# A change to a kernel

A Trainium2 kernel in raw Bass. Each change is traced through the code before it is run; then its result is given, and at the end why.

## The inputs

From the reference program:

~~~python
D_MODEL = 1024
BATCH = 1
SEQ = 512
DEPTH = 2
CHUNK = 64
Q_BLOCK = 128
A_HEADS = 8
A_HEAD_DIM = 64
A_WIDTH = A_HEADS * A_HEAD_DIM
IDX_HEADS = 8
IDX_DIM = 64
TOPK_MAX = 256
B_HEADS = 8
B_Q_LORA = 384
B_KV_LORA = 256
B_NOPE = 64
B_ROPE = 32
B_QK = B_NOPE + B_ROPE
B_V = 64
B_WIDTH = B_HEADS * B_V
ROPE_BASE = 10000.0
REL_BUCKETS = 32
REL_MAX_DIST = 128
D_FF = 2816
CONV_W = 3
EPS = 1e-6
IN_SIZES = (A_WIDTH, A_WIDTH, A_WIDTH,
            IDX_HEADS * IDX_DIM, IDX_DIM, IDX_HEADS,
            B_Q_LORA, B_KV_LORA, B_ROPE,
            D_MODEL, D_MODEL)
IN_COLS = 3 * A_WIDTH + IDX_HEADS * IDX_DIM + IDX_DIM + IDX_HEADS + B_Q_LORA + B_KV_LORA + B_ROPE + 2 * D_MODEL
DEPTH_2 = 1
HEAD_DIM = 64
DIL_PATTERNS = ((128, 1), (512, 4), (2048, 16))
DIL_BLOCK = 128
B_KV_HEADS = 2
B_GROUP = B_HEADS // B_KV_HEADS
CMP_LEN = 32
CMP_STRIDE = 16
CMP_HIDDEN = 128
SEL_BLOCK = 64
SEL_TOPN = 16
SEL_Q_CHUNK = 64
CMP_OVERLAP = (1.0, 2.0, 2.0, 2.0, 1.0)
WIN_LEN = 512
def setup_inputs(seed=0):
    out = dict(first_inputs(seed))
    for name, value in second_inputs(seed + 1).items():
        if name != "x":
            out[name + "_2"] = value
    return out
def setup_inputs(seed=0):
    import zlib
    import numpy as np
    out = dict(_drawn_inputs(seed))
    spreads = {}
    factors = {'rel_bias': 4.186,
     'norm_mix': 2.941,
     'a_q_norm': 8.0,
     'a_k_norm': 8.0,
     'b_cq_norm': 8.0,
     'b_ckv_norm': 8.0,
     'b_q_norm': 8.0,
     'b_k_norm': 8.0,
     'b_gate': 8.0,
     'conv_b': 4.359,
     'norm1_g_2': 8.0,
     'rel_bias_2': 5.532,
     'cmp_k_b1_2': 23.528,
     'cmp_v_b1_2': 64.0,
     'norm2_g_2': 4.819,
     'norm_f_g_2': 7.439}
    for name, (base, spread) in spreads.items():
        noise = np.random.default_rng([zlib.crc32(name.encode()), seed]).standard_normal(out[name].shape)
        drawn = base * np.exp(spread * noise) if base else spread * noise
        out[name] = jnp.asarray(drawn.astype(out[name].dtype))
    for name, factor in factors.items():
        out[name] = (out[name] * factor).astype(out[name].dtype)
    return out
~~~

## The kernel

This version passes the check below. Parts that the changes do not touch are left out, as marked.

~~~python
from contextlib import ExitStack
import numpy as np
import concourse.bass as bass
from concourse import mybir
F32 = mybir.dt.float32
F32R = mybir.dt.float32r
ALU = mybir.AluOpType
ACT = mybir.ActivationFunctionType
P = 128
S = 512
D = 1024
DC = D // P
LAYERS = 2
HEADS = 8
HD = 64
TOPK = 128
QL, KVL = 384, 256
QLC, KVLC = QL // P, KVL // P
QK, ROPE = 96, 32
FF = 2816
FC = FF // P
QB = S // P
NCMP = S // 16 - 1
# ... lines 24 to 26 left out
XPARTS = 4
BIG = 1e30
TAKEN, CLOSED = -3e38, -2e38
WT = 8
RING = 4
SPLIT = 2
HALVES = ((0, 12), (12, 10))
ARENA = 62
WIN = 2 * P * 2 + P
# ... lines 36 to 55 left out
C_ID = 0
# ... lines 57 to 59 left out
C_BOTH = C_QUAD + 34
C_VALID = C_BOTH + 34
# ... lines 62 to 64 left out
C_SIN = C_COS + S
C_CMP = C_SIN + S
C_N = C_CMP + QB * 32
# ... lines 68 to 76 stand in the diff
BESIDE_INDEX = [("cq", 0), ("cq", 1), ("cq", 2), ("ckv", 0), ("ckv", 1), ("qa", 0), ("qa", 1), ("qa", 2), ("qa", 3)]
INDEX_COUNT = (4, 4, 2, 2, 2, 2, 2, 3, 3)
# ... lines 79 to 93 left out
def plan_first():
# ... lines 95 to 104 left out
    for j in range(DC):
        projections, gates = [(("pb", j), "v"), (("pa", j), "v")], [(("gb", j), "a"), (("ga", j), "a")]
        t += gates + projections if j else projections + gates
    t += [(("out", j), "v") for j in range(DC)]
    for part, (first, n) in enumerate(HALVES):
        t += [(("up", j), "v") for j in range(2 * first, 2 * (first + n))]
        t += [(("down", part, j), "v") for j in range(DC)]
    return t
def plan_second():
# ... lines 114 to 120 stand in the diff
    for part, (first, n) in enumerate(HALVES):
        for j in range(first, first + n):
            t += [(("gate", j), "a"), (("upp", j), "v")]
        t += [(("down", part, j), "v") for j in range(DC)]
# ... lines 125 to 137 stand in the diff
MIX, FFN = 0, 1
class Norms:
# ... lines 140 to 166 left out
        self.tiles = len(tiles)
        self.count = count
        self.turns = len(items)
# ... lines 170 to 183 left out
    def wait_done(self, eng, L, key):
        eng.wait_ge(self.tile_done, L * self.tiles + self.index[key] + 1)
    def wait_taken(self, eng, L, key):
        who, c = self.release[self.index[key]]
        eng.wait_ge(self.taken[who], L * self.count[who] + c)
def cols(ap, first, n=1):
    return ap[:, first:first + n]
def two_blocks_kernel(nc, x_t, stream, w1, w2, par1, par2, consts, rows32, rows8, tables, spread, out_t, rows, scratch):
    with ExitStack() as ctx:
        def sb(name, shape, dt=F32):
            return ctx.enter_context(nc.sbuf_tensor(name, shape, dt))
        def sem(name):
            return ctx.enter_context(nc.semaphore(name))
# ... lines 197 to 200 left out
        cst = sb("cst", [P, C_N])
# ... lines 202 to 208 left out
        work = sb("work", [P, 6, S])
        small = sb("small", [P, 128])
# ... lines 211 to 216 left out
        turn = [ctx.enter_context(nc.psum_tensor(f"turned{i}", [P, S], F32)) for i in range(2)]
        stat = [ctx.enter_context(nc.psum_tensor(f"stat{i}", [P, S], F32)) for i in range(2)]
        def chunks(first, n):
            return arena[:, first:first + n, :]
        def parts(hi, lo, step=1):
            def at(k, cols=slice(0, S), rows=slice(0, P)):
# ... lines 223 to 226 left out
        h_mix = parts(24, 54)
        qn, qr, kn, kr = chunks(16, 4), chunks(20, 2), chunks(32, 4), chunks(22, 2)
        turned1 = chunks(54, 2 * SLOTS)
        strips = chunks(24, 8)
# ... lines 231 to 235 left out
        sel = chunks(50, 3)
# ... lines 237 to 244 left out
        aq, ak, av, bq = chunks(0, 4), chunks(4, 4), chunks(8, 4), chunks(12, 4)
        blocks_hi, blocks_lo = (arena_r[:, c:c + 4, :].rearrange("p c (k m) -> p (c k) m", m=P) for c in (32, 36))
# ... lines 247 to 253 stand in the diff
        strips_b = chunks(32, 8)
        y_2 = parts(lambda k: 12 + k if k < 4 else k, lambda k: 54 + k if k < 4 else k - 4)
# ... lines 256 to 260 left out
        ident = cols(cst, C_ID, P)
# ... lines 262 to 266 left out
        negmax, rsum, rinv = small[:, 32:40], small[:, 40:48], small[:, 48:56]
        top8 = small[:, 56:64]
        A = Section(sem, "one_", LAYERS, plan_first(), ITEMS_1)
        B = Section(sem, "two_", 1, plan_second(), ITEMS_2)
        norms = Norms(sem)
        landed = [sem(f"weights_landed{i}") for i in range(RING)]
# ... lines 273 to 284 left out
        strips_last_in = sem("strips_last_in")
# ... lines 286 to 300 left out
        hidden_done = sem("hidden_done")
        hidden_copied = sem("hidden_copied")
# ... lines 303 to 308 stand in the diff
        row_square = sem("row_square")
        row_used = sem("row_used")
# ... lines 311 to 331 left out
        gelu_done = sem("gelu_done")
        gates_ready = sem("gates_ready")
# ... lines 334 to 340 left out
        def prob(n, width):
            n %= PROBS
            return work[:, n, 0:width] if n < 6 else sq[:, n - 6, 0:width]
        def block_bank(n):
            return (turn + stat)[n]
        def latent_bank(name, k):
            return (stat[1] if k % 2 == 0 else turn[1 if name == "cq" else 0])[:, :]
        def plain(eng):
            eng.sem_inc(waited, 1)
# ... lines 350 to 381 left out
        def _(pe):
            state = {"block": 0, "begin": False}
            def matmul(out, lhs, rhs, start, stop, **kw):
                for n, (l, r) in enumerate(((lhs[1], rhs[0]), (lhs[0], rhs[1]), (lhs[0], rhs[0]))):
                    ins = pe.matmul(out, l, r, start=start and n == 0, stop=stop and n == 2, **kw)
                    if state["begin"]:
                        ins.then_inc(weights_begun, 1)
                        state["begin"] = False
                return ins
            def stage(sec, L, tiles, base):
                def weight(i=None, per=0, wide=1):
                    b = state["block"]
                    state["block"] += wide
                    n, at = b // WT, slice(b % WT * P, (b % WT + wide) * P)
                    if b % WT == 0:
                        value = L * tiles + (base + n + 1)
                        if i is not None:
                            value = value + i * per
                        pe.wait_ge(weights_split, value)
                        state["begin"] = True
                    return w_hi[:, n % SPLIT, at], w_lo[:, n % SPLIT, at]
# ... lines 403 to 408 left out
                def linear(key, rhs, nk, m=P, ready=None, signal=h_ready, after={}):
                    ps = bank(key)
                    for k in range(nk):
                        w = weight()
                        if ready is not None:
                            pe.wait_ge(signal, ready + (k + 1))
                        ins = matmul(ps[0:m, :], (w[0][:, 0:m], w[1][:, 0:m]), rhs(k), start=(k == 0), stop=(k == nk - 1))
                        if k == nk - 1:
                            ins.then_inc(sec.tile_done, 1)
                        if k in after:
                            after[k]()
# ... lines 420 to 474 left out
                def spread_rows(key, norm):
# ... lines 476 to 483 left out
                    for rows, start in ((rows_hi, True), (rows_lo, False)):
                        g = slice(64 * c, 64 * c + 64) if kind in ("qr", "kr") else slice(32 * c, 32 * c + 4)
                        at = dict(ka=P, kn=P, qr=2 * P, kr=3 * P).get(kind, 0)
                        ins = pe.matmul(out[:, :], spread_r[g, at:at + P], rows[g, :], start=start, stop=not start)
# ... lines 488 to 494 stand in the diff
                            beside[i]()
                        if i < sec.pairs:
                            pair = items[2 * i:2 * i + 2]
                            banks = [bank(("score",) + item) for item in pair]
                            score(banks, pair)
                        if LAG_TURN <= i < sec.pairs + LAG_TURN:
                            for n in (2 * (i - LAG_TURN), 2 * (i - LAG_TURN) + 1):
                                pe.wait_ge(sec.prob_odd if n % 2 else sec.prob_even, L * sec.pairs + n // 2 + 1)
                                if n >= 2:
                                    pe.wait_ge(sec.turn_taken, L * sec.turns + n - 1)
# ... lines 505 to 509 left out
                        if i >= LAG_PV:
                            m = i - LAG_PV
                            pair = items[2 * m:2 * m + 2]
                            _, _, b = pair[0]
                            if ready is not None:
                                ready(m)
# ... lines 516 to 528 stand in the diff
                def linear_tiles(key, rhs, nk, ready=None, signal=None):
                    linear_pair((key(0), key(1)), rhs, nk, ready=ready, signal=signal)
# ... lines 531 to 539 left out
            with pe.Fori(0, LAYERS) as L:
                state["block"] = 0
                weight, bank, lines, token_major, norm_sum, attention, linear_tiles, sums = stage(A, L, W1_TILES, 0)
                linear, linear_pair = lines
# ... lines 544 to 610 left out
                def last_keys():
                    head_sums("ka", 0, 0, False, True)
                    spread_b(3)()
# ... lines 614 to 624 left out
                    def products():
                        if b == 0:
                            spread_a(3)()
                            value_weights.extend(weight(wide=4) for _ in range(KVLC))
                        ps = bank(("vb", b))
                        for k in range(KVLC):
                            ins = matmul(ps[:, :], ckv(k, slice(b * P, (b + 1) * P)), value_weights[k], start=(k == 0),
                                         stop=(k == KVLC - 1))
                        ins.then_inc(A.tile_done, 1)
                        if b == LAG_TURN - 1:
                            spreads_over()
# ... lines 636 to 691 left out
                    n0 = A.tile_no(("up", 2 * first))
# ... lines 693 to 709 left out
                    linear_tiles(lambda j: ("down", part, j), parts(*hid), n, L * FC + first, hid_done)
# ... lines 711 to 716 left out
            linear, linear_pair = lines
            linear_pair((("aq", 0), ("aq", 1)), h_mix, DC, ready=LAYERS * 5 * DC,
                        beside={2: lambda: norm_sum(LAYERS, MIX)}, used=True)
# ... lines 720 to 725 left out
            def hidden_steps(first, last):
                for k in range(first, last):
                    pe.wait_ge(w1_ready, k // 2 + 1)
                    at = slice(k % 2 * 2 * P, k % 2 * 2 * P + 2 * P)
# ... lines 730 to 733 left out
            def hidden_over():
                pe.wait_ge(hidden_copied, 1)
                plain(pe)
                pe.transpose(turn[0][:, 0:P], work[:, 0, 0:P], ident).then_inc(hidden_turned, 1)
            def compressed():
                pe.wait_ge(w1_ready, 9)
                pe.wait_ge(gelu_done, 1)
# ... lines 741 to 747 stand in the diff
            hidden_steps(0, 6)
            linear(("bq", 1), h_mix, DC)
            hidden_steps(6, 16)
# ... lines 751 to 762 stand in the diff
                for e in range(2):
                    r = slice(e * HD, e * HD + HD)
                    if kind == "A":
                        if (h, b, e) == (0, 0, 0):
                            B.wait_taken(pe, 0, ("av", QB - 1))
# ... lines 768 to 777 stand in the diff
                                        start=True, stop=True)
                    ins.then_inc(B.tile_done, 1)
            def values2(item, k):
                kind, h, b = item
# ... lines 782 to 792 stand in the diff
                v0, a0, at = B.release[n0 + 1][1] - 1, B.release[n0][1] - 1, state["block"]
                pe.wait_ge(B.taken["v"], v0)
                if part == 0:
                    linear_pair((("gate", 0), ("upp", 0)), h_ffn, DC, ready=LAYERS * 5 * DC + 2 * DC,
                                beside={2: lambda: norm_sum(LAYERS, FFN)}, used=True)
# ... lines 798 to 811 left out
                linear_tiles(lambda j: ("down", part, j), parts(*hid), n, LAYERS * FC + first, hid_done)
            norm_sum(LAYERS + 1, MIX)
        @block.scalar
        def _(act):
# ... lines 816 to 820 left out
            def load_strips(dst, t, signal):
                act.wait_ge(rows_out, 16 * (t + 1))
                row = P * (WIN - 1)
                src = bass.AP(tensor=scratch.tensor, offset=t * HEADS * row + P - 1,
                              ap=[[WIN - 2, P], [row, HEADS], [1, S]])
                act.dma_start(dst[:, :, :], src).then_inc(signal, 16)
# ... lines 827 to 859 left out
            def norm_upper(base, dst, used=None, last=None):
                for k in range(DC):
# ... lines 862 to 867 left out
                    act.activation(dst(k)[0], turn[k % 2][:, :], ACT.Copy).then_inc(normed_hi, 1)
            def p1col(L, c):
                return p1[:, bass.ds(L * PC_N + c, 1)]
            def take(sec, L, key, dst, rows=P):
                act.activation(dst, psum[sec.tile_no(key) % 4][0:rows, :], ACT.Copy).then_inc(sec.taken["a"], 1)
            def attention(sec, L, turned, width, beside={}):
                items = sec.items
                for n in range(len(items) + 2 * LAG_TURN):
                    if n in beside:
                        beside[n]()
                    if n < len(items):
                        sec.wait_taken(act, L, ("score",) + items[n])
                        w = width(items[n])
                        act.activation(prob(n, w), prob(n, w), ACT.Exp, scale=-1.0,
                                       bias=negmax[:, n % 8:n % 8 + 1], accum_out=rsum[:, n % 8:n % 8 + 1])\
                           .then_inc(sec.exp_done, 1)
                    if n >= 2 * LAG_TURN:
                        m = n - 2 * LAG_TURN
                        kind, h, b = items[m]
# ... lines 887 to 894 stand in the diff
                if k % (DC // XPARTS) == 0:
                    act.wait_ge(load_x[k // (DC // XPARTS)], 16)
# ... lines 897 to 900 left out
            with act.Fori(0, LAYERS) as L:
# ... lines 902 to 909 left out
                norm_upper(L * 3 * DC, h_mix, L * 2 * (DC - 1), lambda: A.wait_done(act, L, ("qi", 1)))
# ... lines 911 to 915 left out
                act.activation(ki[HD:P, 0, :], both[HD:P, :], ACT.Copy).then_inc(A.taken["a"], 1)
# ... lines 917 to 978 left out
                    n0 = A.tile_no(("up", 2 * first))
# ... lines 980 to 1017 left out
            for n in range(8):
# ... lines 1019 to 1022 left out
                act.activation(turn[n % 2][:, :], w1_in[:, n, :], ACT.Copy).then_inc(w1_upper, 1)
# ... lines 1024 to 1027 left out
            act.activation(turn[0][:, 0:P + HD], w2_in, ACT.Copy).then_inc(w1_upper, 1)
            repeat_rows(act, 1)
            repeat_rows(act, 2)
            B.wait_taken(act, 0, ("v2", QB - 1))
            act.activation(arena[:, 46, 0:QB * 24], arena[:, 46, 0:QB * 24], ACT.Sigmoid).then_inc(gates_ready, 1)
# ... lines 1033 to 1036 left out
            load_strips(strips_b, 2, strips_branch_in)
            act.wait_ge(gelu_arg, 1)
# ... lines 1039 to 1049 stand in the diff
                square(LAYERS, FFN, k)
            root(LAYERS, FFN)
# ... lines 1052 to 1055 left out
            for part, (first, n) in enumerate(HALVES):
                n0 = B.tile_no(("gate", first))
                with act.Fori(0, n // 2) as i:
                    for s in (0, 2):
                        act.wait_ge(B.tile_done, i * 4 + (n0 + s + 1))
                        act.activation(work[:, s, :], psum[(n0 + s) % 4][:, :], ACT.Silu).then_inc(B.taken["a"], 1)
                    act.wait_ge(hid_done, i * 2 + (LAYERS * FC + first + 2))
            for k in range(DC):
                B.wait_taken(act, 0, ("down", 1, k))
# ... lines 1065 to 1067 left out
        def _(dve):
# ... lines 1069 to 1073 left out
            def split(src, dst):
                dve.tensor_copy(dst[0], src)
                dve.drain()
                return dve.tensor_tensor(dst[1], src, dst[0].bitcast(F32), ALU.subtract)
# ... lines 1078 to 1139 left out
            def norm_input(base, gain, scale, dst, pair=None, keep=newton[:, :], pair_at=3):
                for k in range(DC + 1):
                    if k < DC:
                        if k >= 2:
                            dve.drain()
                        dve.scalar_tensor_tensor(out=turn[k % 2][:, :], in0=x[:, k, :], scalar=gain(k), in1=scale,
                                                 op0=ALU.mult, op1=ALU.mult).then_inc(normed, 1)
                    if k >= 1:
                        hi, lo = dst(k - 1)
                        dve.wait_ge(normed_hi, base + k)
                        dve.tensor_tensor(lo, turn[(k - 1) % 2][:, :], hi.bitcast(F32), ALU.subtract).then_inc(h_ready, 1)
                    if k == pair_at and pair is not None:
                        dve.tensor_copy(keep, scale)
                        dve.drain()
                        pair(keep)
            def attention(sec, L, bias, width, gate, target, beside):
                items, group = sec.items, 0
                for i in range(sec.pairs + LAG_PV):
                    beside(i)
                    if i < sec.pairs:
                        for n in (2 * i, 2 * i + 1):
                            ps = tile(sec, L, ("score",) + items[n])
                            if n >= PROBS:
                                dve.wait_ge(sec.turn_done, L * len(items) + n - PROBS + 1)
                            w, c, masks = width(items[n]), n % 8, bias(items[n])
                            plain(dve)
                            took(dve.tensor_tensor_reduce(prob(n, w), ps[:, 0:w], masks, 1.0, 3e38,
                                                          ALU.add, ALU.min, negmax[:, c:c + 1]), sec)
# ... lines 1168 to 1181 stand in the diff
                        part, column = prob(n, width(items[n])), rinv[:, n % 8:n % 8 + 1]
                        scale = gate(items[n])
                        dve.tensor_scalar(part, part, column, scale, ALU.mult,
                                          ALU.bypass if scale is None else ALU.mult).then_inc(sec.prob_odd, 1)
                    if i >= LAG_PV and closes(items[2 * (i - LAG_PV)]):
                        m = i - LAG_PV
                        kind, h, _ = items[2 * m]
                        dve.wait_ge(sec.pv_done, L * sec.pairs + m + 1)
                        split(stat[group % 2][:, :], target(kind, h // 2)).then_inc(sec.pv_taken, 1)
                        group += 1
# ... lines 1192 to 1346 left out
                    n0 = A.tile_no(("up", 2 * first))
# ... lines 1348 to 1374 left out
                    ps = tile(B, 0, ("aq", c))[:, :]
# ... lines 1376 to 1405 left out
            def scaled_queries(name, dst, first, last):
                for c in range(first, last):
                    took(dve.tensor_scalar(dst[:, c, :], tile(B, 0, (name, c))[:, :], -HD ** -0.5, None, ALU.mult), B)
# ... lines 1409 to 1415 left out
            for n in range(9):
# ... lines 1417 to 1419 left out
                dve.tensor_tensor(lower_part, raw, upper_part.bitcast(F32), ALU.subtract).then_inc(w1_ready, 1)
            for b in range(QB):
                ps = tile(B, 0, ("v2", b))
# ... lines 1423 to 1431 left out
            dve.drain()
            dve.tensor_tensor(t, u, u, ALU.mult)
            dve.drain()
            dve.tensor_scalar(t, t, 0.044715, 1.0, ALU.mult, ALU.add)
            dve.drain()
            dve.tensor_tensor(t, t, u, ALU.mult).then_inc(gelu_arg, 1)
            dve.wait_ge(gelu_tanh, 1)
            dve.tensor_scalar(th, th, 1.0, 0.5, ALU.add, ALU.mult)
# ... lines 1440 to 1456 stand in the diff
                if kind == "A":
                    return None
                at = 3 * h + ("cmp", "sel", "win").index(kind)
                return gates[:, b, at:at + 1]
            def strips_landed(i):
                if i == 0:
# ... lines 1463 to 1470 stand in the diff
            norm_input(LAYERS * 3 * DC + DC, lambda k: cols(p2, P2_N2 + k), scale, h_ffn,
                       lambda kept: scale_pair(B, 0, (("gate", 0), ("upp", 0)), kept))
            for part, (first, n) in enumerate(HALVES):
                n0 = B.tile_no(("gate", first))
                a0 = B.release[n0][1] - 1
                with dve.Fori(0, n // 2) as i:
                    for s in (1, 3):
# ... lines 1478 to 1481 left out
                        dve.drain()
                        split(t, [arena_r[:, bass.ds(i * 2 + (h + s // 2), 1), :] for h in hid]).then_inc(hid_done, 1)
                residual(B, 0, lambda j: ("down", part, j), (LAYERS + 1, MIX) if part == 1 else None)
            dve.drain()
            last = inverse_root(LAYERS + 1, MIX)
# ... lines 1487 to 1491 left out
        def _(pool):
            whole, values = (WT, P), (WT // 4, V2)
# ... lines 1494 to 1497 left out
            def split_upper(number, s, arrived, begun=None, used=whole):
                pool.wait_ge(landed[s], arrived)
                pool.wait_ge(weights_begun, (number if begun is None else begun) + 1)
                plain(pool)
                n, width = used
                pool.tensor_tensor(blocks_of(w_hi[:, s % SPLIT, :], used), blocks_of(ring[:, s, :], used),
                                   cols(cst, C_ONE).unsqueeze(1).to_broadcast([P, n, width]), ALU.mult)\
                    .then_inc(weights_hi, 1)
            def split_lower(number, s, used=whole):
                pool.wait_ge(weights_hi, number + 1)
                pool.tensor_tensor(blocks_of(w_lo[:, s % SPLIT, :], used), blocks_of(ring[:, s, :], used),
                                   blocks_of(w_hi[:, s % SPLIT, :].bitcast(F32), used), ALU.subtract)\
                    .then_inc(weights_split, 1)
# ... lines 1511 to 1513 left out
            def group(number, turn):
                for s in range(RING):
                    split_tile(number + s, s, turn * 16 + 16)
            def normalise(sec, L, n, gate):
# ... lines 1518 to 1524 stand in the diff
            pads = W1_BLOCKS["pad"] // WT
            early, go_on = before // RING * RING, before + pads
            assert go_on % RING == RING - SPLIT
            pool.wait_ge(load_first, 16)
            with pool.Fori(0, LAYERS) as L:
# ... lines 1530 to 1540 left out
                pool.memset(maskb[0:64, S - 64:S], BIG).then_inc(maskb_ready, 1)
                pool.wait_ge(weights_split, L * W1_TILES + before)
                for n in range(before, go_on):
                    pool.wait_ge(landed[n % RING], place(n)[2])
                    pool.sem_inc(weights_hi, 1)
                    pool.sem_inc(weights_split, 1)
                for n in range(0, A.turns, 2):
# ... lines 1548 to 1551 left out
                    if n == A.turns // 4 + 2:
                        pool.wait_ge(strips_in, L * 16 + 16)
                        plain(pool)
                        pool.memset(strips[0:64, :, S - 64:S], BIG).then_inc(strips_ready, 1)
                    normalise(A, L, n, None)
# ... lines 1557 to 1563 stand in the diff
                    used[first + n] = values if k == "v2" else whole
                at += blocks
            for n in range(first, ready):
# ... lines 1567 to 1583 stand in the diff
def _bucket_one(rel):
    nb, exact = 16, 8
# ... lines 1586 to 1594 left out
def _constants():
# ... lines 1596 to 1610 left out
            c[r:r + 16, C_COS:C_COS + S] = np.cos(ang)
            c[r:r + 16, C_SIN:C_SIN + S] = np.sin(ang)
# ... lines 1613 to 1618 stand in the diff
    dist = S - 1 - np.arange(WIN)
    onehot = np.zeros((32, 2 * WIN), np.float32)
# ... lines 1621 to 1637 left out
def _blocks(w, order="col", width=P):
    k = w.shape[0] // P
    n = -(-w.shape[1] // width)
    out = np.zeros((n, k, P, P), w.dtype)
    for j in range(n):
        part = w[:, j * width:(j + 1) * width]
        out[j, :, :, :part.shape[1]] = part.reshape(k, P, part.shape[1])
    if order == "row":
        out = out.transpose(1, 0, 2, 3)
    return out.reshape(n * k, P, P)
def _paired(blocks, k):
    first = blocks[:2 * k].reshape(2, k, P, P).transpose(1, 0, 2, 3).reshape(-1, P, P)
# ... lines 1650 to 1654 left out
        gates = np.concatenate([gb_j, ga_j])
# ... lines 1656 to 1659 left out
    for at, n in HALVES:
        c = slice(at * P, (at + n) * P)
        pair = [_blocks(w[:, c]).reshape(n, DC, 1, P, P) for w in (first, second)]
# ... lines 1663 to 1667 left out
    first = np.stack([a[k][0].reshape(16, P, P) for k in ("cmp_k_w1_2", "cmp_v_w1_2")], axis=1)
# ... lines 1669 to 1672 left out
def _stream(a):
    parts = []
    for l in range(LAYERS):
# ... lines 1676 to 1683 left out
        turned, straight = _blocks(uq[:, :, HD:].reshape(QL, -1)), _blocks(uq[:, :, :HD].reshape(QL, -1))
# ... lines 1685 to 1690 left out
        up = a["w_up"][l]
# ... lines 1692 to 1694 left out
    aq, ak, av, bq, kc, vc, ksl, vsl, kw, vw, gl = np.split(z, np.cumsum(sizes)[:-1], axis=1)
    parts += [_paired(_blocks(aq[:, :2 * P]), DC), _paired(_blocks(np.concatenate([kc, vc], axis=1)), DC)]
# ... lines 1697 to 1703 stand in the diff
    b = np.concatenate(parts)
    assert b.shape[0] == WT * (LAYERS * W1_TILES + W2_TILES)
    return np.ascontiguousarray(b.reshape(-1, WT, P, P).transpose(0, 2, 1, 3)).reshape(-1, P, WT * P)
def _parameters(a):
    p = np.zeros((P, LAYERS, PC_N), np.float32)
    for l in range(LAYERS):
# ... lines 1710 to 1715 left out
        for gain, plain, turned in ((a["b_q_norm"][l], PC_BQ, PC_BQR), (a["b_k_norm"][l], PC_BK, PC_BKR)):
            q[:, plain], q[:, turned] = np.tile(gain[:HD], 2), np.tile(gain[HD:], 4)
# ... lines 1718 to 1752 left out
    rows = nc.dram_tensor("bias_kept", (3 * HEADS, WIN), F32, kind="Internal").ap()
# ... lines 1754 to 1757 left out
~~~

## The check

Each version is built for the chip and then run in the instruction-level simulator with its race detector on. The run must end, and the outputs must be finite and agree with the reference within bounds. A version can fail by a data race, a semaphore race, a deadlock, NaN or inf, wrong values, a read of memory that it has not written, or a refusal by the build. The simulator fills memory that was never written with NaN and refuses most reads of bytes that still belong to an earlier tile.

## Change 1, to the kernel above

~~~diff
--- before.py
+++ after.py
@@ -68,9 +68,9 @@
 W1_BLOCKS = dict(qi=32, misc=8, cq=24, ckv=16, qa=32, uqr=6, uqn=12, kn=8, fill=6, ka=32, va=32, vb=8, pad=24, merge=192,
                  out=64, up=352, down=176)
 W1_TILES = sum(W1_BLOCKS.values()) // WT
-W2_BLOCKS = dict(aq0=16, kc=8, vc=8, ksl=8, kw=8, bq0=8, v2=32, bq=24, aq=16, ak=32, av=32, out=64, up=352, down=176,
+W2_BLOCKS = dict(aq0=16, kc=8, vc=8, ksl=8, kw=8, bq0=8, v2=32, bq=24, aq=16, ak=24, av=32, ak3=8, out=64, up=352, down=176,
                  pad=16)
-BEFORE_ATTENTION_2 = ("aq0", "kc", "vc", "ksl", "kw", "bq0", "v2", "bq", "aq", "ak", "av")
+BEFORE_ATTENTION_2 = ("aq0", "kc", "vc", "ksl", "kw", "bq0", "v2", "bq", "aq", "ak", "av", "ak3")
 W2_TILES = sum(W2_BLOCKS.values()) // WT
 assert W1_TILES % RING == 0 and W2_TILES % RING == 0
 INDEX = [(b, h) for b in range(1, QB) for h in range(HEADS)]
@@ -114,7 +114,7 @@
     t = [(("aq", c), "v") for c in range(2)]
     t += [((name,), "v") for name in ("kc", "vc", "ksl", "kw")] + [(("bq", 0), "v")]
     t += [(("v2", b), "v") for b in range(QB)] + [(("bq", c), "v") for c in range(1, 4)]
-    t += [(("aq", c), "v") for c in range(2, 4)] + [(("ak", c), "v") for c in range(4)]
+    t += [(("aq", c), "v") for c in range(2, 4)] + [(("ak", c), "v") for c in range(3)]
     t += [(("av", b), "v") for b in range(QB)]
     t += attention_tiles(ITEMS_2)
     t += [(("out", j), "v") for j in range(DC)]
@@ -125,13 +125,13 @@
     return t
 LAG_TURN, LAG_PV, SLOTS, PROBS = 3, 4, 4, 8
 ITEMS_1 = [(k, 2 * c + e, b) for k in "ba" for c in range(HEADS // 2) for b in range(QB) for e in range(2)]
-ITEMS_2 = [(k, 2 * c + e, b) for c in range(HEADS // 2) for k in ("cmp", "sel", "win") for b in range(QB)
+ITEMS_2 = [(k, 2 * c + e, b) for c in range(HEADS // 2) for k in ("sel", "win") for b in range(QB)
            for e in range(2)]
 ITEMS_2 += [("A", 2 * c + e, b) for c in range(HEADS // 2) for b in range(QB) for e in range(2)]
 def opens(item):
-    return item[2] == 0 and item[0] not in ("sel", "win")
+    return item[2] == 0 and item[0] != "win"
 def closes(item):
-    return item[2] == QB - 1 and item[0] not in ("cmp", "sel")
+    return item[2] == QB - 1 and item[0] != "sel"
 def attention_tiles(items):
     return [(("score",) + item, "v") for item in items]
 NORMS = 2 * LAYERS + 3
@@ -247,7 +247,7 @@
         gelu = parts(40, 41)
         w1_in, w1_hi, w1_lo = arena[:, 16:24, :], arena_r[:, 4:12, :], arena_r[:, 16:24, :]
         w2_in, w2_hi, w2_lo = arena[:, 42, 0:P + HD], arena_r[:, 43, 0:P + HD], arena_r[:, 42, 0:P + HD]
-        k_cmp, v_cmp = chunks(44, 1), chunks(45, 1)
+        k_cmp, v_cmp, cmp_turned = chunks(44, 1), chunks(45, 1), chunks(40, 2)
         gates = arena[:, 46, 0:QB * 24].rearrange("p (b n) -> p b n", n=24)
         ksl, kw, v2 = chunks(47, 2), chunks(49, 2), chunks(51, 2)
         turned2 = chunks(16, 2 * SLOTS)
@@ -303,6 +303,14 @@
         hidden_turned = sem("hidden_turned")
         compressed_done = sem("compressed_done")
         compressed_copied = sem("compressed_copied")
+        cmp_score = sem("cmp_score")
+        cmp_masked = sem("cmp_masked")
+        cmp_exp = sem("cmp_exp")
+        cmp_prob = sem("cmp_prob")
+        cmp_turn = sem("cmp_turn")
+        cmp_taken = sem("cmp_taken")
+        keys_done = sem("keys_done")
+        keys_taken = sem("keys_taken")
         selected = sem("selected")
         rope_raw = sem("rope_raw")
         rope_ready = sem("rope_ready")
@@ -488,7 +496,7 @@
                     ins.then_inc(spread_done, 1)
                 def row_sums():
                     return latent_sums, head_sums, rope_sums, spread_rows
-                def attention(score, values, turned, keys, beside={}, ready=None):
+                def attention(score, values, turned, keys, beside={}, ready=None, opening=None):
                     items, group = sec.items, 0
                     for i in range(sec.pairs + LAG_PV):
                         if i in beside:
@@ -516,13 +524,14 @@
                             pe.wait_ge(sec.turn_taken, L * sec.turns + 2 * m + 2)
                             if opens(pair[0]) and group >= 2:
                                 pe.wait_ge(sec.pv_taken, L * sec.groups + group - 1)
+                            opened = opens(pair[0]) and opening is not None and opening(stat[group % 2], pair)
                             nk, width = keys(pair[0])
                             for k in range(nk):
                                 for e in range(2):
                                     ins = pe.matmul(stat[group % 2][e * HD:(e + 1) * HD, b * P:(b + 1) * P],
                                                     values(pair[e], k),
                                                     turned[0:width, 2 * (m % SLOTS) + e, k * P:(k + 1) * P],
-                                                    start=(opens(pair[0]) and k == 0),
+                                                    start=(opens(pair[0]) and not opened and k == 0),
                                                     stop=(closes(pair[0]) and k == nk - 1), skip_group_check=True)
                             ins.then_inc(sec.pv_done, 1)
                             group += closes(pair[0])
@@ -741,7 +750,7 @@
                 matmul(turn[1][:, 0:64], (w2_hi[:, 0:P], w2_lo[:, 0:P]), gelu(0, slice(0, 64)), start=True, stop=True,
                        skip_group_check=True)
                 for g in range(2):
-                    ins = matmul(turn[1][0:32, 64 + g * HD:64 + (g + 1) * HD], gelu(0, slice(64 + g * 32, 96 + g * 32)),
+                    ins = matmul(turn[1][:, 64 + g * HD:64 + (g + 1) * HD], gelu(0, slice(64 + g * P, 64 + g * P + P)),
                                  (w2_hi[:, P:P + HD], w2_lo[:, P:P + HD]), start=True, stop=True, skip_group_check=True)
                 ins.then_inc(compressed_done, 1)
             pe.wait_ge(blocks_ready, 4)
@@ -751,12 +760,54 @@
             linear(("bq", 2), h_mix, DC, after={3: hidden_over})
             linear(("bq", 3), h_mix, DC)
             linear(("aq", 2), h_mix, DC, after={1: compressed})
-            linear(("aq", 3), h_mix, DC)
-            for c in range(4):
-                linear(("ak", c), h_mix, DC)
+            def compare(b):
+                def scores():
+                    if b == 0:
+                        B.wait_taken(pe, 0, ("bq", 3))
+                        pe.wait_ge(compressed_copied, 1)
+                        plain(pe)
+                    for h in range(HEADS):
+                        r = slice(h % 2 * HD, h % 2 * HD + HD)
+                        ins = pe.matmul(block_bank(b)[:, h * 32:h * 32 + 32], bq[r, h // 2, b * P:(b + 1) * P],
+                                        k_cmp[r, 0, h // 4 * 32:h // 4 * 32 + 32], start=True, stop=True,
+                                        skip_group_check=True)
+                    ins.then_inc(cmp_score, 1)
+                return scores
+            def turn_compared(b):
+                def turns():
+                    pe.wait_ge(cmp_prob, b + 1)
+                    plain(pe)
+                    for g in range(2):
+                        ins = pe.transpose(block_bank(b)[:, g * P:(g + 1) * P], work[:, b, g * P:(g + 1) * P], ident)
+                    ins.then_inc(cmp_turn, 1)
+                return turns
+            linear(("aq", 3), h_mix, DC, after={2 * b + 1: compare(b) for b in range(QB)})
+            linear(("ak", 0), h_mix, DC)
+            for c in range(1, 3):
+                linear(("ak", c), h_mix, DC, after={3: turn_compared(2 * c - 2), 7: turn_compared(2 * c - 1)})
             token_major("av", h_mix, DC)
-            B.wait_taken(pe, 0, ("bq", 3))
-            pe.wait_ge(compressed_copied, 1)
+            pe.wait_ge(cmp_taken, QB)
+            plain(pe)
+            def last_keys(part):
+                def products():
+                    for k in (2 * part, 2 * part + 1):
+                        ins = matmul(stat[1][:, :], weight(), h_mix(k), start=(k == 0), stop=(k == DC - 1),
+                                     skip_group_check=True)
+                    if part == 3:
+                        ins.then_inc(keys_done, 1)
+                return products
+            def compressed_values(bank, pair):
+                kind, h, _ = pair[0]
+                if kind != "sel":
+                    return False
+                if h == 2:
+                    pe.wait_ge(keys_taken, 1)
+                    plain(pe)
+                for e in range(2):
+                    r, g = slice((h + e) % 4 * 32, (h + e) % 4 * 32 + 32), h // 4
+                    pe.matmul(bank[e * HD:(e + 1) * HD, :], v_cmp[r, 0, g * HD:(g + 1) * HD], cmp_turned[r, g, :],
+                              start=True, stop=False, skip_group_check=True)
+                return True
             def score2(banks, pair):
                 kind, h, b = pair[0]
                 keys, queries = slice(0, (b + 1) * P), slice(b * P, (b + 1) * P)
@@ -768,10 +819,6 @@
                             plain(pe)
                         ins = pe.matmul(banks[e][:, keys], aq[r, h // 2, queries], ak[r, h // 2, keys],
                                         start=True, stop=True)
-                    elif kind == "cmp":
-                        g = h // 4
-                        ins = pe.matmul(banks[e][:, 0:NCMP], bq[r, h // 2, queries],
-                                        k_cmp[r, 0, g * 32:g * 32 + NCMP], start=True, stop=True)
                     else:
                         k = ksl if kind == "sel" else kw
                         ins = pe.matmul(banks[e][:, keys], bq[r, h // 2, queries], k[r, h // 4, keys],
@@ -782,11 +829,10 @@
                 if kind == "A":
                     return av[:, k, h * HD:(h + 1) * HD]
                 g = h // 4
-                if kind == "cmp":
-                    return v_cmp[0:NCMP, 0, g * HD:(g + 1) * HD]
                 c = k % 2 * 256 + (kind == "win") * P + g * HD
                 return v2[:, k // 2, c:c + HD]
-            attention(score2, values2, turned2, lambda item: (1, NCMP) if item[0] == "cmp" else (item[2] + 1, P))
+            attention(score2, values2, turned2, lambda item: (item[2] + 1, P),
+                      {part + 1: last_keys(part) for part in range(4)}, opening=compressed_values)
             linear_tiles(lambda j: ("out", j), y_2, DC, 0, B.pv_taken)
             for part, (first, n) in enumerate(HALVES):
                 n0 = B.tile_no(("gate", first))
@@ -887,8 +933,8 @@
                         if m >= 2 * SLOTS:
                             act.wait_ge(sec.pv_done, L * sec.pairs + m // 2 - SLOTS + 1)
                         act.wait_ge(sec.turn_done, L * len(items) + m + 1)
-                        rows, w = (NCMP, P) if kind == "cmp" else (P, (b + 1) * P)
-                        act.activation(turned[0:rows, m % (2 * SLOTS), 0:w], turn[m % 2][0:rows, 0:w], ACT.Copy)\
+                        w = (b + 1) * P
+                        act.activation(turned[:, m % (2 * SLOTS), 0:w], turn[m % 2][:, 0:w], ACT.Copy)\
                            .then_inc(sec.turn_taken, 1)
             act.wait_ge(load_p1, 16)
             for k in range(DC):
@@ -1039,11 +1085,20 @@
             act.activation(work[:, 3, 0:P], work[:, 2, 0:P], ACT.Tanh, scale=GELU_C).then_inc(gelu_tanh, 1)
             act.wait_ge(compressed_done, 1)
             act.activation(k_cmp[:, 0, 0:64], turn[1][:, 0:64], ACT.Copy)
-            act.activation(v_cmp[0:NCMP, 0, 0:P], turn[1][0:NCMP, 64:64 + P], ACT.Copy).then_inc(compressed_copied, 1)
+            act.activation(v_cmp[:, 0, 0:P], turn[1][:, 64:64 + P], ACT.Copy).then_inc(compressed_copied, 1)
             load_table(ACT.Exp)
-            B.wait_done(act, 0, ("av", QB - 1))
-            load_strips(strips, 1, strips_last_in)
-            attention(B, 0, turned2, lambda item: NCMP if item[0] == "cmp" else (item[2] + 1) * P)
+            for b in range(QB):
+                act.wait_ge(cmp_masked, b + 1)
+                act.activation(work[:, b, 0:2 * P], work[:, b, 0:2 * P], ACT.Exp, scale=-1.0).then_inc(cmp_exp, 1)
+            for b in range(QB):
+                act.wait_ge(cmp_turn, b + 1)
+                act.activation(cmp_turned[:, :, b * P:(b + 1) * P],
+                               block_bank(b)[:, 0:2 * P].rearrange("p (g q) -> p g q", q=P), ACT.Copy).then_inc(cmp_taken, 1)
+            def take_keys():
+                act.wait_ge(keys_done, 1)
+                act.activation(ak[:, 3, :], stat[1][:, :], ACT.Copy).then_inc(keys_taken, 1)
+                load_strips(strips, 1, strips_last_in)
+            attention(B, 0, turned2, lambda item: (item[2] + 1) * P, {10: take_keys})
             for k in range(DC):
                 B.wait_taken(act, 0, ("out", k))
                 raw_upper(LAYERS * 5 * DC + 2 * DC, k, lambda k: cols(p2, P2_N2 + k), h_ffn)
@@ -1168,14 +1223,10 @@
                     if 1 <= i <= sec.pairs:
                         c, (kind, _, b) = 2 * (i - 1) % 8, items[2 * (i - 1)]
                         dve.wait_ge(sec.exp_done, L * len(items) + 2 * i)
-                        if kind in ("cmp", "sel", "win"):
+                        if kind in ("sel", "win"):
                             dve.tensor_scalar(rsum[:, c:c + 2], rsum[:, c:c + 2], 1e-30, None, ALU.max)
                             dve.drain()
                         ins = dve.reciprocal(rinv[:, c:c + 2], rsum[:, c:c + 2])
-                        if kind == "cmp" and b == 0:
-                            dve.drain()
-                            ins = dve.tensor_tensor(rinv[:, c:c + 2], rinv[:, c:c + 2],
-                                                    cols(cst, C_VALID).to_broadcast([P, 2]), ALU.mult)
                         ins.then_inc(sec.inverse_ready, 1)
                         dve.drain()
                         n = 2 * i - 1
@@ -1440,17 +1491,54 @@
             dve.drain()
             dve.tensor_tensor(t, th, u, ALU.mult)
             dve.drain()
-            split(t, gelu(0, slice(0, P))).then_inc(gelu_done, 1)
+            split(t[:, 0:HD], gelu(0, slice(0, HD)))
+            repeated = [part.rearrange("p (g r n) -> p g r n", r=4, n=32) for part in gelu(0, slice(HD, HD + 2 * P))]
+            split(t[:, HD:P].rearrange("p (g n) -> p g n", n=32).unsqueeze(2).to_broadcast([P, 2, 4, 32]), repeated)\
+                .then_inc(gelu_done, 1)
             scaled_queries("bq", bq, 2, 4)
-            scaled_queries("aq", aq, 2, 4)
-            for c in range(4):
+            scaled_queries("aq", aq, 2, 3)
+            def by_head(ap):
+                return ap.unsqueeze(2).to_broadcast([P, HEADS, 32])
+            def mask_compared(b):
+                part, least = work[:, b, 0:2 * P].rearrange("p (h n) -> p h n", n=32), small[:, 64 + 8 * b:72 + 8 * b]
+                hidden_keys = cst[:, C_CMP + b * 32:C_CMP + b * 32 + 32].unsqueeze(1).to_broadcast([P, HEADS, 32])
+                dve.wait_ge(cmp_score, b + 1)
+                dve.tensor_tensor(part, block_bank(b)[:, 0:2 * P].rearrange("p (h n) -> p h n", n=32), hidden_keys, ALU.add)
+                dve.drain()
+                dve.tensor_reduce(least, part, mybir.AxisListType.X, ALU.min)
+                dve.drain()
+                dve.tensor_tensor(part, part, by_head(least), ALU.subtract).then_inc(cmp_masked, 1)
+            def norm_compared(b):
+                part, share = work[:, b, 0:2 * P].rearrange("p (h n) -> p h n", n=32), small[:, 8 * b:8 * b + 8]
+                dve.wait_ge(cmp_exp, b + 1)
+                dve.tensor_reduce(share, part, mybir.AxisListType.X, ALU.add)
+                dve.drain()
+                dve.tensor_scalar(share, share, 1e-30, None, ALU.max)
+                dve.drain()
+                dve.reciprocal(share, share)
+                dve.drain()
+                if b == 0:
+                    dve.tensor_tensor(share, share, cols(cst, C_VALID).to_broadcast([P, HEADS]), ALU.mult)
+                    dve.drain()
+                dve.tensor_tensor(share, share, gates[:, b, 0:24:3], ALU.mult)
+                dve.drain()
+                dve.tensor_tensor(part, part, by_head(share), ALU.mult).then_inc(cmp_prob, 1)
+            dve.wait_ge(gates_ready, 1)
+            mask_compared(0)
+            mask_compared(1)
+            norm_compared(0)
+            scaled_queries("aq", aq, 3, 4)
+            mask_compared(2)
+            norm_compared(1)
+            mask_compared(3)
+            norm_compared(2)
+            norm_compared(3)
+            for c in range(3):
                 took(dve.tensor_copy(ak[:, c, :], tile(B, 0, ("ak", c))[:, :]), B)
             for b in range(QB):
                 took(dve.tensor_copy(av[:, b, :], tile(B, 0, ("av", b))[:, :]), B)
             def bias2(item):
                 kind, h, b = item
-                if kind == "cmp":
-                    return cst[:, C_CMP + b * 32:C_CMP + b * 32 + NCMP]
                 return (strips if kind == "A" else strips_b)[:, h, (QB - 1 - b) * P:S]
             def gate2(item):
                 kind, h, b = item
@@ -1463,8 +1551,9 @@
                     dve.wait_ge(strips_branch_in, 16)
                 if B.items[2 * min(i, B.pairs - 1)][0] == "A":
                     dve.wait_ge(strips_last_in, 16)
-            dve.wait_ge(gates_ready, 1)
-            attention(B, 0, bias2, lambda item: NCMP if item[0] == "cmp" else (item[2] + 1) * P, gate2,
+            dve.wait_ge(cmp_turn, QB)
+            plain(dve)
+            attention(B, 0, bias2, lambda item: (item[2] + 1) * P, gate2,
                       lambda kind, c: y_2(c + (4 if kind == "A" else 0)), strips_landed)
             residual(B, 0, lambda j: ("out", j), (LAYERS, FFN), (LAYERS * 2 * DC + DC, h_ffn))
             scale = inverse_root(LAYERS, FFN)
@@ -1518,7 +1607,7 @@
                 kind, h, b = sec.items[n]
                 pool.wait_ge(sec.inverse_ready, L * sec.pairs + n // 2 + 1)
                 plain(pool)
-                part = prob(n, NCMP if kind == "cmp" else (b + 1) * P)
+                part = prob(n, (b + 1) * P)
                 pool.tensor_scalar(part, part, rinv[:, n % 8:n % 8 + 1], 1.0 if gate is None else gate, ALU.mult,
                                    ALU.mult).then_inc(sec.prob_even, 1)
             before = -(-sum(W1_BLOCKS[k] for k in ("qi", "misc", "cq", "ckv", "qa", "ka", "va", "uqr", "uqn", "kn", "fill", "vb")) // WT)
@@ -1557,7 +1646,7 @@
                 with pool.Fori((go_on + SPLIT) // RING, W1_TILES // RING) as i:
                     group(L * W1_TILES + i * RING, L * (W1_TILES // RING) + i)
             first, last = LAYERS * W1_TILES, LAYERS * W1_TILES + W2_TILES - W2_BLOCKS["pad"] // WT
-            ready = first + sum(W2_BLOCKS[k] for k in BEFORE_ATTENTION_2) // WT + 1
+            ready = first + sum(W2_BLOCKS[k] for k in BEFORE_ATTENTION_2) // WT
             at, used = 0, {}
             for k, blocks in W2_BLOCKS.items():
                 for n in range(at // WT, -(-(at + blocks) // WT)):
@@ -1567,17 +1656,25 @@
                 split_tile(n, n % RING, 16 * (n // RING + 1), used[n])
             for n in range(0, B.turns, 2):
                 kind, h, b = B.items[n]
+                if n in (10, 26):
+                    m = ready + n // 26
+                    pool.wait_ge(keys_done, 1)
+                    split_upper(m, m % RING, 16 * (m // RING + 1), ready)
+                if n in (18, 42):
+                    m = ready + n // 42
+                    split_lower(m, m % RING)
                 if kind == "A":
                     normalise(B, 0, n, None)
                     continue
-                if (kind, h, b) == ("cmp", 0, 0):
+                if n == 0:
                     pool.wait_ge(gates_ready, 1)
                     plain(pool)
                 at = 3 * h + ("cmp", "sel", "win").index(kind)
                 normalise(B, 0, n, gates[:, b, at:at + 1])
-            for n in range(ready, -(-ready // RING) * RING):
+            go_on = ready + SPLIT
+            for n in range(go_on, -(-go_on // RING) * RING):
                 split_tile(n, n % RING, 16 * (n // RING + 1))
-            with pool.Fori(-(-ready // RING), last // RING) as i:
+            with pool.Fori(-(-go_on // RING), last // RING) as i:
                 group(i * RING, i)
             for n in range(last // RING * RING, last):
                 split_tile(n, n % RING, 16 * (n // RING + 1))
@@ -1613,6 +1710,7 @@
     t, n = np.arange(S), np.arange(NCMP)
     hidden = (n[None, :] * 16 + 31) > t[:, None]
     for b in range(QB):
+        c[:, C_CMP + 32 * b + NCMP] = BIG
         c[:, C_CMP + 32 * b:C_CMP + 32 * b + NCMP] = np.where(hidden[b * P:(b + 1) * P], BIG, 0)
     c[:, C_VALID] = np.arange(P) >= 31
     c[:, C_EPS] = EPS
@@ -1697,7 +1795,7 @@
     q, keys = _blocks(bq), _blocks(ak)
     parts += [_blocks(ksl), _blocks(kw), q[:DC]]
     parts += [_blocks(np.concatenate([vsl, vw, gl, np.zeros((D, P), z.dtype)], axis=1), "row")]
-    parts += [q[DC:], _blocks(aq[:, 2 * P:]), keys, _blocks(av, "row")]
+    parts += [q[DC:], _blocks(aq[:, 2 * P:]), keys[:3 * DC], _blocks(av, "row"), keys[3 * DC:]]
     parts += [_paired(_blocks(np.roll(a["w_out_2"][0], -D // 2, axis=0)), DC)]
     parts += _ffn(a["w_gate_2"][0], a["w_up_2"][0], a["w_down_2"][0])
     parts += [np.zeros((W2_BLOCKS["pad"], P, P), z.dtype)]
~~~

### Trace

1. Hunks in order.
- `W2_BLOCKS` splits `ak=32` into `ak=24` and `ak3=8` placed after `av`; `BEFORE_ATTENTION_2` gains `ak3`.
- `plan_second` drops tile `("ak", 3)`; `ITEMS_2` loses its 32 `cmp` items; `opens`/`closes` follow.
- `cmp_turned` takes arena chunks 40 and 41. Eight semaphores are new.
- PE: `opening` hook, wider `v_cmp` product, `compare`, `turn_compared`, `last_keys`, `compressed_values`.
- ACT: full `v_cmp` copy, four Exp, four evacuations, `take_keys` at n=10.
- DVE: repeated GELU split, `mask_compared`, `norm_compared`, order of takes, wait on `cmp_turn`.
- Pool: `ready` loses its `+ 1`; two tiles are split inside attention.
- Constants: column 31 of each mask block is `BIG`. Stream: fourth key block moves behind `av`.

2. Stream and tile counts. 16+8+8+8+8+8+32+24+16+24+32 = 184 blocks precede `ak3`, which is therefore exactly local tile 23. The host order `keys[:3 * DC], _blocks(av, "row"), keys[3 * DC:]` matches PE consumption: ak 0..2, `token_major("av")`, then `last_keys`. W1 is 1024 blocks, 128 tiles per layer, so `first`=256, `ready`=256+24=280, `go_on`=282, `last`=256+98=354. The tail runs 282 and 283, Fori 71..87 covers 284..351, then 352 and 353. Every tile from `first` up to `last` is split once.

3. Do the two in-attention splits overwrite weights in use? Tile 280 goes to split slot 0, last holding tile 278; tile 281 goes to slot 1, holding tile 279, the `ak3` tile. `split_upper(..., ready)` waits `weights_begun` for the value that tile 280 would wait for, not one beyond, so 281 does not wait for a tile consumed after attention. Slot 1 is protected by `pool.wait_ge(keys_done, 1)`, incremented by the final matmul of part 3. At n=10 m=280, at n=18 its lower part; at n=26 m=281, at n=42 its lower part (18//42=0, 42//42=1). `split_lower` waits `weights_hi` m+1, already met. There are 96 items, so all four values of n occur. The start value of `weights_begun` is left out.

4. Can `keys_done` deadlock? PE issues parts at i=1..4, before score pair i. At i=4 it needs nothing beyond scores 0..3 and the turns of pair 0. Pool has normalised n=0..8 before waiting, and pair 4 at n=8 itself follows PE i=4. ACT reaches n=10 after Exp of items 8 and 9, which are pair 4, scored after part 3. Its turned copies 0..3 need `turn_done` 4, PE i=4. Nothing before `keys_done` needs ACT past n=9. No cycle.

5. `stat[1]` and `h_mix`. `last_keys` accumulates into `stat[1]` at i=1..4. Its prior reader is ACT's evacuation of block 3; `pe.wait_ge(cmp_taken, QB)` covers it. Group 0 has eight pairs, pv at i=4..11, in `stat[0]`; group 1 opens at i=12, h=2, where `pe.wait_ge(keys_taken, 1)` stands. That wait also orders ACT's write of `ak[:, 3, :]` before heads 6 and 7 read it. `strips` overlays `h_mix` chunks 24..31, and its load moved into `take_keys` behind `keys_done`. `y_2` lower chunk 54 overlays `h_mix`, but DVE writes it only after `pv_done` 8, later on PE than part 3.

6. Comparison pipeline by hand. `compare(0)` waits `("bq", 3)` taken and `compressed_copied`, so `turn[1]` is free of ACT's copy. It writes columns h*32 of `block_bank(0)`=`turn[0]`; b=1,2,3 use `turn[1]`, `stat[0]`, `stat[1]`. Each of the eight has `start=True`: the PSUM page says this clears bits, not data, so earlier columns survive. DVE `mask_compared(b)` waits `cmp_score` b+1; ACT Exp waits `cmp_masked` b+1; `norm_compared(b)` waits `cmp_exp` b+1; PE transposes on `cmp_prob` b+1 back into the bank DVE has finished with; ACT copies on `cmp_turn` b+1. Every dependent DVE pair has a `drain`.

7. Order of the three engines. PE runs aq3 with four compares, ak0, then ak1 and ak2 with turns. DVE takes bq2, bq3, aq2, masks 0 and 1, norm 0, then aq3, matching plan order. ak0 needs bq2's bank, ak1 bq3's, ak2 aq2's, av0 aq3's. Turn 3, in ak2, needs norm 3, which needs only score 3, issued in aq3. `gates_ready` is incremented on ACT before the GELU wait. No loop.

8. Do the eight products of `compare` conflict? `r = slice(h % 2 * HD, ...)` alternates row tiles 0 and 64 with all four output quadrants of one bank, 32 columns each. The PSUM page of the Trainium skill says different row tiles writing one bank × quadrant at once collide on hardware. No semaphore separates them; only PE queue order does. The matmul page says MATMULs start and complete in program order, yet also that row tiles overlap. Whether the checker models overlap inside one engine is not settled by the printed lines. This remains a possible fault of kind B. `compressed_values` also uses row tiles 32 apart, but e=0 and e=1 land in different quadrants.

9. Values. Queries are scaled negative, hence minimum and `scale=-1.0`. Rows t<31 have all entries 1e30, difference 0, Exp 1, share times `C_VALID` gives 0. Column 31 carries `BIG`, giving exactly 0 for other rows. Column h*32+n transposes to partition h%4*32+n of plane h//4, and `v_cmp` is repeated four times along partitions by the `repeated` split, so `r` selects matching rows. The gate `0:24:3` is index 3h. Opening writes all 512 columns of each half with start, later products add: the sum of cmp, sel and win as before.

10. Finite column 31? `k_cmp` and `v_cmp` row 31 now meet an add or a zero product, so NaN would spread. Hidden filling is left out, but the old code already transposed all 128 hidden columns, split all of them and multiplied 32 columns, so those bytes were written; only their value is unseen.

11. Overlays. `cmp_turned` 40..41 is `gelu`; its last reader precedes `compressed_done`. `work[:, b]` is reused by attention only after `dve.wait_ge(cmp_turn, QB)`. `small` 0:32 and 64:96 fit in 128 columns; their other names are left out. The GELU broadcast operand has three free dims, g, r, n, which fits the three-dimensional pattern. The new PSUM reads have one PSUM operand each.

12. Bank parity. Tiles ahead of `out` are now 23+96=119, odd; printed users take `tile_no % 4` or `(n0 + s) % 4`, so the shift follows through.

13. Weighing: no certain fault was found. The leading possibility is a row-tile PSUM conflict in `compare`, then an unseen owner of `small` or a non-finite column 31. The riskiest new access, tile 281 over `ak3`'s slot, is closed by `pool.wait_ge(keys_done, 1)`. A pass is expected.

Verdict before the run: it passes the check (chance of passing: 74 in 100).

### Result

The version failed with a data race.

~~~text
PsumBankConflict: PSUM bank conflict (core 0): PE WRITE(turned0) and the earlier PE WRITE(turned0) both use PSUM bank 4, partitions 0-31, and nothing orders them: the earlier instruction is PE instruction #7505 and engine PE is only synchronized with PE instructions through #7480. PSUM collision: two Tensor Engine matmuls from different row tiles (stationary operands at SBUF partitions 0 and 64, tiling mode 64x128) write the same PSUM bank quadrant (partitions 0-127 and 0-127) without ordering. The PE array runs different row tiles of one tiling mode concurrently; on trn2 this is NRT error 1004 (PSUM_COLLISION) at 4 or more fp32 columns per matmul and silently wrong sums at 1-2 columns.
Prior Instruction I-5110 :  PE Matmult out=[dt.float32@turned0_set:[[512, 128], [1, 32]]] in=[dt.float32@arena_set+22528:[[31744, 64], [1, 32]], dt.float32@arena_set+6144:[[31744, 64], [1, 128]]] start_tensor_calc=True stop_tensor_calc=True tile_size=(64, 128) tile_position=(0, 0) 
Current Instruction I-5111 :  PE Matmult out=[dt.float32@turned0_set+32:[[512, 128], [1, 32]]] in=[dt.float32@arena_set+2054144:[[31744, 64], [1, 32]], dt.float32@arena_set+2037760:[[31744, 64], [1, 128]]] start_tensor_calc=True stop_tensor_calc=True tile_size=(64, 128) tile_position=(64, 0) 
~~~

## Trying a fix

Step 8 of the trace already found this: PE #5110 and #5111 are heads 0 and 1 of `compare(0)`, row tiles 0 and 64, writing columns 0 and 32 of `turned0`, bank 4. A repair needs a PE wait on completion between even and odd heads.

~~~diff
--- before.py
+++ after.py
@@ -767,10 +767,14 @@
                         pe.wait_ge(compressed_copied, 1)
                         plain(pe)
-                    for h in range(HEADS):
-                        r = slice(h % 2 * HD, h % 2 * HD + HD)
-                        ins = pe.matmul(block_bank(b)[:, h * 32:h * 32 + 32], bq[r, h // 2, b * P:(b + 1) * P],
-                                        k_cmp[r, 0, h // 4 * 32:h // 4 * 32 + 32], start=True, stop=True,
-                                        skip_group_check=True)
-                    ins.then_inc(cmp_score, 1)
+                    for e in range(2):
+                        r = slice(e * HD, e * HD + HD)
+                        if e == 1:
+                            pe.wait_ge(cmp_score, 2 * b + 1)
+                            plain(pe)
+                        for h in range(e, HEADS, 2):
+                            ins = pe.matmul(block_bank(b)[:, h * 32:h * 32 + 32], bq[r, h // 2, b * P:(b + 1) * P],
+                                            k_cmp[r, 0, h // 4 * 32:h // 4 * 32 + 32], start=True, stop=True,
+                                            skip_group_check=True)
+                        ins.then_inc(cmp_score, 1)
                 return scores
             def turn_compared(b):
@@ -1503,5 +1507,5 @@
                 part, least = work[:, b, 0:2 * P].rearrange("p (h n) -> p h n", n=32), small[:, 64 + 8 * b:72 + 8 * b]
                 hidden_keys = cst[:, C_CMP + b * 32:C_CMP + b * 32 + 32].unsqueeze(1).to_broadcast([P, HEADS, 32])
-                dve.wait_ge(cmp_score, b + 1)
+                dve.wait_ge(cmp_score, 2 * b + 2)
                 dve.tensor_tensor(part, block_bank(b)[:, 0:2 * P].rearrange("p (h n) -> p h n", n=32), hidden_keys, ALU.add)
                 dve.drain()
~~~

Each block now runs four products on row tile 0, waits for the last one's increment, then runs four on row tile 64. `cmp_score` counts two per block, so PE waits for 2b+1 and DVE for 2b+2; no semaphore is added, and PE waits only for its own issued work. `compressed_values` needs no such wait, since its two row tiles write different quadrants. A later fault, such as the value in column 31 or the owner of `small`, may still show. Chance of passing: 72 in 100.

The patched version passed the check.

The run confirms that the wait for `2 * b + 1` orders the two row tiles and that nothing else fails the check; the patched version was not run on a chip. The patch cures the fault, giving up any overlap between the even and odd heads of one block. "PE #5110 and #5111" mislabels I-5110 and I-5111: the message's # number for the earlier one is #7505. "needs a PE wait" is too strong; separate banks would also do.

## Why change 1 failed

The rule that decides is in the message and in the PSUM page of the Trainium skill: TensorE writes from different row tiles of one tiling mode may not reach one bank × quadrant at the same time, and software must order them; disjoint columns do not help. Before the change, `score2` wrote each head's `cmp` product to its own `banks[e]`, so the two row tiles of a pair never shared a bank. A chip would be harmed: the page measures error 1004 at 4 or more columns.

The trace in hindsight. Step 8 reached the very lines and then left the question at "Whether the checker models overlap inside one engine is not settled by the printed lines". The PSUM page settles it for the chip, and in-order start and completion does not keep two matmuls from overlapping, as the packing section of the matmul page shows. With no wait between an even head and the odd head after it, the fault was certain when `compare` ran its loop. Step 13 kept it only as "The leading possibility" and forecast a pass.

Step 8's clearing of `compressed_values` holds for the two products of one call, and the patched version passed with those lines unchanged. Step 6 treated the shared bank only as a matter of cleared bits, which was the lesser question there.

To carry over. When a change packs several matmuls with operands at different start partitions into one PSUM bank, compare the row tile and output quadrants of every two that no completion wait separates, neighbours or not. Different row tiles of one tiling mode on a shared quadrant need a wait or an explicit drain between them or separate banks; PE queue order is not enough.
